# A change to a kernel

A Trainium2 kernel in Tile for eight cores. Each change is traced through the code before it is run; then its result is given, and at the end why.

## The inputs

From the reference program:

~~~python
D_MODEL = 1024
BATCH = 1
SEQ = 256
DEPTH = 2
N_EVEN = (DEPTH + 1) // 2
N_ODD = DEPTH // 2
EPS = 1e-6
GRID_W = 64
MEM_LEN = 256
MEM_HEADS = 4
MEM_HEAD_DIM = 64
MEM_WIDTH = MEM_HEADS * MEM_HEAD_DIM
NA_HEADS = 12
NA_HEAD_DIM = 64
NA_WIDTH = NA_HEADS * NA_HEAD_DIM
NA_WIN_ROWS = 8
NA_WIN_COLS = 16
NA_QBLOCK = 16
NA_BAND = 32
GLA_HEADS = 4
GLA_DK = 96
GLA_DV = 192
GLA_KW = GLA_HEADS * GLA_DK
GLA_VW = GLA_HEADS * GLA_DV
GLA_GATE_RANK = 16
GLA_GATE_NORM = 16.0
GLA_CHUNK = 64
D_FF = 2816
N_EXPERTS = 8
TOP_K = 2
D_FF_EXPERT = 3584
MOE_BLOCK = 256
MIX_WIDTH = NA_WIDTH + MEM_WIDTH
EVEN_IN = 3 * NA_WIDTH + MEM_WIDTH
ODD_IN = 2 * GLA_KW + 2 * GLA_VW + 2 * GLA_GATE_RANK + MEM_WIDTH
kernel_name = "hybrid_natten_gla_moe_encoder"
_drawn_inputs = setup_float32
def setup_float32(seed: int = 0) -> dict:
    key = jax.random.key(0)
    ks = iter(jax.random.split(key, 32))
    D = D_MODEL
    def nrm(shape, scale):
        return scale * jax.random.normal(next(ks), shape, jnp.float32)
    def gain(shape):
        return 1.0 + nrm(shape, 0.02)
    return {
        "x": nrm((BATCH, SEQ, D), 1.0),
        "mem": nrm((BATCH, MEM_LEN, D), 1.0),
        "even_norm1": gain((N_EVEN, D)),
        "even_w_in": nrm((N_EVEN, D, EVEN_IN), D ** -0.5),
        "even_rpb": nrm((N_EVEN, NA_HEADS, 2 * NA_WIN_ROWS - 1, 2 * NA_WIN_COLS - 1), 0.2),
        "even_w_out": nrm((N_EVEN, MIX_WIDTH, D), MIX_WIDTH ** -0.5),
        "even_norm2": gain((N_EVEN, D)),
        "even_w_gate": nrm((N_EVEN, D, D_FF), D ** -0.5),
        "even_w_up": nrm((N_EVEN, D, D_FF), D ** -0.5),
        "even_w_down": nrm((N_EVEN, D_FF, D), D_FF ** -0.5),
        "odd_norm1": gain((N_ODD, D)),
        "odd_w_in": nrm((N_ODD, D, ODD_IN), D ** -0.5),
        "odd_w_gk_fwd": nrm((N_ODD, GLA_GATE_RANK, GLA_KW), GLA_GATE_RANK ** -0.5),
        "odd_b_gk_fwd": nrm((N_ODD, GLA_KW), 0.1),
        "odd_w_gk_bwd": nrm((N_ODD, GLA_GATE_RANK, GLA_KW), GLA_GATE_RANK ** -0.5),
        "odd_b_gk_bwd": nrm((N_ODD, GLA_KW), 0.1),
        "odd_g_norm": gain((N_ODD, GLA_DV)),
        "odd_w_out": nrm((N_ODD, MIX_WIDTH, D), MIX_WIDTH ** -0.5),
        "odd_norm2": gain((N_ODD, D)),
        "odd_w_router": nrm((N_ODD, D, N_EXPERTS), D ** -0.5),
        "odd_w_gate": nrm((N_ODD, N_EXPERTS, D, D_FF_EXPERT), D ** -0.5),
        "odd_w_up": nrm((N_ODD, N_EXPERTS, D, D_FF_EXPERT), D ** -0.5),
        "odd_w_down": nrm((N_ODD, N_EXPERTS, D_FF_EXPERT, D), D_FF_EXPERT ** -0.5),
        "mem_norm": gain((D,)),
        "w_mem_kv": nrm((D, 2 * MEM_WIDTH), D ** -0.5),
        "final_norm": gain((D,)),
    }
def setup_float32(seed=0):
    import zlib
    import numpy as np
    out = dict(_drawn_inputs(seed))
    spreads = {}
    factors = {'even_norm1': 2.964,
     'odd_b_gk_fwd': 17.678,
     'mem_norm': 8.0,
     'final_norm': 21.973,
     'even_norm2': 5.982,
     'odd_w_gk_fwd': 7.024,
     'odd_w_gk_bwd': 8.0,
     'odd_b_gk_bwd': 8.0,
     'odd_g_norm': 59.508,
     'odd_norm2': 8.0,
     'odd_norm1': 2.762}
    for name, (base, spread) in spreads.items():
        noise = np.random.default_rng([zlib.crc32(name.encode()), seed]).standard_normal(out[name].shape)
        drawn = base * np.exp(spread * noise) if base else spread * noise
        out[name] = __import__('jax').numpy.asarray(drawn.astype(out[name].dtype))
    for name, factor in factors.items():
        out[name] = (out[name] * factor).astype(out[name].dtype)
    return out
def setup_inputs():
    return {k: jnp.asarray(v).astype(jnp.bfloat16) for k, v in setup_float32(0).items()}
~~~

## The kernel

This version passes the check below. Parts that the changes do not touch are left out, as marked.

~~~python
from concourse import mybir
import concourse.bass as bass
import numpy as np
A = mybir.AluOpType
F = mybir.ActivationFunctionType
AX = mybir.AxisListType
bf = mybir.dt.bfloat16
f32 = mybir.dt.float32
i32 = mybir.dt.int32
hp = mybir.dt.float16
ALL = ("core_a", "core_b", "hbm")
GROUPS = [list(range(8))]
EPS = 1e-6
# ... lines 14 to 26 left out
def _const_table():
# ... lines 28 to 30 left out
    ident = np.eye(128)
# ... lines 32 to 36 left out
    first, second = (p < 64)[None, :], (p >= 64)[None, :]
    Mf = np.where(second, (row >= 64) & (row <= col), 0.0) - np.where(first, (row > col) & (row < 64), 0.0)
    Mb = np.where(first, (row >= col) & (row < 64), 0.0) - np.where(second, (row >= 64) & (row < col), 0.0)
    tf = np.concatenate([(row > col) * 1.0, Mf, (row <= col) * 1.0], 1) / 16
    tb = np.concatenate([(row >= col) * 1.0, Mb, (row < col) * 1.0], 1) / 16
    anti = ((c64[:, None] == c64[None, :]) & (p[:, None] % 64 + p[None, :] % 64 == 63)) * 1.0
    parts = dict(ident=ident, anti=anti, mask=mask, below=below, fwd=fwd, tf=tf, tb=tb)
# ... lines 44 to 49 left out
def kernel(tc, ins, outs):
    nc = tc.nc
    V, S, T, G, SP = nc.vector, nc.scalar, nc.tensor, nc.gpsimd, nc.sync
    import ml_dtypes
    table, offs = _const_table()
    ctab = nc.inline_tensor(table.astype(ml_dtypes.bfloat16), name="ctab")
    ds = bass.ds
# ... lines 57 to 60 left out
    with es:
        P = es.enter_context(tc.sbuf_pool(name="persist", bufs=1))
        pp = es.enter_context(tc.psum_pool(name="ps", bufs=1))
        def bank(dt=f32):
            n = 512 if dt == f32 else 1024
            return pp.tile([128, n], dt, name="b", tag="b", bufs=8)
        wg = P.tile([128, 8, 3584], bf, name="wg")
        wu = P.tile([128, 8, 3584], bf, name="wu")
        cst = P.tile([128, table.shape[1]], bf, name="cst")
        C = {k: cst[:, a:b] for k, (a, b) in offs.items()}
        ident = C["ident"]
        identh = P.tile([128, 128], hp, name="identh")
        idf = P.tile([128, 128], f32, name="idf")
        onesh = P.tile([128, 1], hp, name="onesh")
        ones16 = P.tile([128, 128], bf, name="ones16")
        ones = P.tile([128, 1], bf, name="ones")
        iota = P.tile([128, 256], bf, name="iota")
        epsc = P.tile([128, 1], f32, name="epsc")
        G.memset(onesh[:], 1.0)
        G.memset(ones[:], 1.0)
        G.memset(epsc[:], EPS)
        G.memset(ones16[:], 1.0 / 16)
        G.iota(iota[:], pattern=[[1, 256]], base=0, channel_multiplier=0, allow_small_or_imprecise_dtypes=True)
        EXP_LN, EXP_TANH = "natural_log_exp_and_others", "exp_and_others"
        def small(n, name, dt=f32):
            return P.tile([128, n], dt, name=name)
        def rsqrt(ss, n, mul, name, keep=False):
            x = small(n, name + "x")
            y = small(n, name + "y")
            V.tensor_scalar(x[:], ss, mul, EPS, op0=A.mult, op1=A.add)
            G.tensor_tensor(y[:], x[:], mhalf[:, 0:n], op=A.pow)
            return x if keep else None, y
        mhalf = small(2, "mhalf")
        G.memset(mhalf[:], -0.5)
        def rsqrt_act(ss, mul, name):
            x, y = small(2, name + "x"), small(2, name + "y")
            S.activation(x[:], ss, F.Ln, bias=epsc[:], scale=mul)
            S.activation(y[:], x[:], F.Exp, scale=-0.5)
            return y
        def exchange(dst, src, pattern, kind="repeat", then=()):
            with tc.collective(replica_groups=GROUPS, shared_outs=[dst], sems=1) as cc:
                (recv,) = cc.sems
                inc = cc.remote_dma_broadcast_einops(dst, src, remote_sem=recv, **{kind: pattern})
                for d in then:
                    tc.keep_in_program_order(G.memset(d, 0.0))
# ... lines 106 to 112 left out
        def gate_of(n):
            return [d[0:1, 0, 0:1] for d, _ in chunks[:n]]
        def load_chunks(n):
            for d, s_ in chunks[:n]:
                SP.dma_start(out=d, in_=s_)
            del chunks[:n]
        Ectx = contextlib.ExitStack()
        E = Ectx.enter_context(tc.sbuf_pool(name="early", bufs=1))
        E1ctx = contextlib.ExitStack()
        E1 = E1ctx.enter_context(tc.sbuf_pool(name="stage1", bufs=1))
        ordered.enter_context(tc.manual_schedule(engines={ET.PE, ET.DVE, ET.Activation, ET.SP}))
        x = ins["x"]
        mem = ins["mem"]
# ... lines 126 to 131 stand in the diff
        pidv = V.partition_id()
# ... lines 133 to 147 stand in the diff
        SP.dma_start(out=wkv[:, :, 64:128], in_=wmv[:, :, ds(jj * 64 + 256, 64)])
        w1 = wu[:, :, 2816:3584]
        win = ins["even_w_in"][0].rearrange("(k p) n -> p k n", p=128)
        SP.dma_start(out=w1[:, :, 0:256], in_=win[:, :, ds(jj * 192, 256)])
        SP.dma_start(out=w1[:, :, 256:512], in_=win[:, :, ds(jj * 192 + 768, 256)])
        bias = E1.tile([128, 3, 4, 64], bf, name="bias")
        rpb = ins["even_rpb"]
        for qr in range(2):
            for a_ in range(4):
                off = (jj * 45 + 7 - hf * 2 - qr + a_) * 31 - 48
                src = bass.AP(rpb, off, [[1, 64], [465, 3], [1, 64]])
                SP.dma_start(out=bias[qr * 64:(qr + 1) * 64, :, a_, :], in_=src)
        SP.dma_start(out=w1[:, :, 512:768], in_=win[:, :, ds(jj * 192 + 1536, 256)])
        SP.dma_start(out=w1[:, :, 192:256], in_=win[:, :, ds(jj * 64 + 2304, 64)])
        SP.dma_start(out=cst[:, 320:], in_=ctab[:, 320:])
        xo = E1.tile([128, 2, 128], bf, name="xo")
        SP.dma_start(out=xo[:], in_=x[0].rearrange("(t p) d -> p t d", p=128)[:, :, ds(pid * 128, 128)])
        wo1 = E.tile([128, 4, 2, 128], bf, name="wo1")
        w_o = ins["even_w_out"][0]
        SP.dma_start(out=wo1[:, :, 0, :], in_=w_o[0:768, :].rearrange("(j r) n -> r j n", j=4)[0:128])
        SP.dma_start(out=wo1[0:64, :, 1, :], in_=w_o[0:768, :].rearrange("(j r) n -> r j n", j=4)[128:192])
        SP.dma_start(out=wo1[64:128, :, 1, :], in_=w_o[768:1024, :].rearrange("(j r) n -> r j n", j=4))
        wgu = E.tile([128, 8, 704], bf, name="wgu")
        SP.dma_start(out=wgu[:, :, 0:352], in_=ins["even_w_gate"][0].rearrange("(k p) n -> p k n", p=128))
        SP.dma_start(out=wgu[:, :, 352:704], in_=ins["even_w_up"][0].rearrange("(k p) n -> p k n", p=128))
        wd = E.tile([128, 3, 1024], bf, name="wd")
        wdv = ins["even_w_down"][0]
        def load_down():
# ... lines 176 to 181 stand in the diff
            SP.dma_start(out=wi[:, :, 96:128], in_=woin[:, :, 2304:2336])
            SP.dma_start(out=wi[:, :, 0:96], in_=woin[:, :, ds(jj * 96 + 384, 96)])
            SP.dma_start(out=wi[:, :, 128:224], in_=woin[:, :, ds(jj * 96, 96)])
            SP.dma_start(out=wi[:, :, 224:288], in_=woin[:, :, ds(jj * 64 + 2336, 64)])
        def load_odd1():
            SP.dma_start(out=wi[:, :, 288:384], in_=woin[:, :, ds(pid * 96 + 1536, 96)])
            SP.dma_start(out=wi[:, :, 384:640], in_=woin[:, :, ds(jj * 192 + 768, 256)])
        wgk = E.tile([128, 192], bf, name="wgk")
        G.memset(wgk[96:128, :], 0.0)
        bgk = E.tile([128, 192], bf, name="bgk")
        gnb = E.tile([128, 96], bf, name="gnb")
        wo2 = E.tile([128, 8, 128], bf, name="wo2")
        w_o2 = ins["odd_w_out"][0]
        wr = P.tile([128, 8], bf, name="wr")
        g4own = P.tile([128, 1], bf, name="g4own")
        gfin = P.tile([128, 128], bf, name="gfin")
        def load_odd2():
            SP.dma_start(out=wgk[96:112, 0:96], in_=ins["odd_w_gk_fwd"][0][:, ds(jj * 96, 96)])
            SP.dma_start(out=wgk[112:128, 96:192], in_=ins["odd_w_gk_bwd"][0][:, ds(jj * 96, 96)])
            SP.dma_start(out=bgk[:, 0:96], in_=ins["odd_b_gk_fwd"][0, ds(jj * 96, 96)].partition_broadcast(128))
            SP.dma_start(out=bgk[:, 96:192], in_=ins["odd_b_gk_bwd"][0, ds(jj * 96, 96)].partition_broadcast(128))
            SP.dma_start(out=gnb[:], in_=ins["odd_g_norm"][0, ds(hf * 96, 96)].partition_broadcast(128))
            SP.dma_start(out=wo2[0:96], in_=w_o2[0:768, :].rearrange("(r p) n -> p r n", p=96))
            SP.dma_start(out=wo2[96:128], in_=w_o2[768:1024, :].rearrange("(r p) n -> p r n", p=32))
            SP.dma_start(out=wr[:], in_=ins["odd_w_router"][0][ds(pid * 128, 128), :])
            SP.dma_start(out=g4own[:], in_=ins["odd_norm2"][0, ds(pid * 128, 128)].unsqueeze(1))
            SP.dma_start(out=gfin[:], in_=ins["final_norm"][ds(pid * 128, 128)].partition_broadcast(128))
        zz = E.tile([128, 512], bf, name="zz")
        G.memset(zz[:], 0.0)
        def warm(n):
            b = bank()
            for _ in range(n):
                T.matmul(b[:], zz[:, 0:128], zz[:], start=True, stop=True)
        warm(6)
        pg = bank(bf)
        gT = P.tile([128, 40], f32, name="gT")
        T.transpose(pg[:, 0:40], graw[:], ident[0:40, 0:40])
        sx, smm = small(2, "sx"), small(2, "smm")
        ux = E1.tile([128, 2, 1024], hp, name="ux")
        um = E1.tile([128, 2, 1024], hp, name="um")
        S.activation(ux[:, 0, :], x_sb[:, 0, :], F.Square, accum_out=sx[:, 0:1])
        V.tensor_copy(identh[:], ident)
        V.scalar_tensor_tensor(ux[:, 1, :], x_sb[:, 1, :], 1.0, x_sb[:, 1, :], op0=A.mult, op1=A.mult, accum_out=sx[:, 1:2])
        rx = rsqrt_act(sx[:], 1.0 / 1024, "rx")
        for t in range(2):
            S.activation(um[:, t, :], mem_sb[:, t, :], F.Square, accum_out=smm[:, t:t + 1])
        rm = rsqrt_act(smm[:], 1.0 / 1024, "rm")
# ... lines 229 to 253 stand in the diff
        kT = E1.tile([128, 2, 256], hp, name="kT")
        v1 = E1.tile([128, 2, 192], hp, name="v1")
# ... lines 256 to 277 stand in the diff
            o = sc[u % 2][:, (u // 2) * 256:(u // 2) * 256 + 256]
            if u < 3:
                T.matmul(o, C["anti"], bias[:, u].rearrange("p a k -> p (a k)"), start=True, stop=False)
                T.matmul(o, qT[lo:lo + 64, ti, :], kT[lo:lo + 64, ti, :], start=False, stop=True)
            else:
                T.matmul(o, qT[64:128, 1, :], kmT[64:128, :], start=True, stop=True)
        LO, TI = (0, 64, 0, 64), (0, 0, 1, 1)
        nmx, sm, rc = small(4, "nmx"), small(4, "sm"), small(4, "rc")
        Pm = E1.tile([128, 4, 256], hp, name="Pm")
        PT = E1.tile([128, 4, 2, 128], hp, name="PT")
        def soft(u):
            s_ = sc[u % 2][:, (u // 2) * 256:(u // 2) * 256 + 256]
            V.tensor_reduce(nmx[:, u:u + 1], s_, axis=AX.X, op=A.max, negate=True)
            S.activation(Pm[:, u, :], s_, F.Exp, bias=nmx[:, u:u + 1], scale=1.0, accum_out=sm[:, u:u + 1])
        def norm_p(u):
            V.reciprocal(rc[:, u:u + 1], sm[:, u:u + 1])
            V.tensor_scalar(Pm[:, u, :], Pm[:, u, :], rc[:, u:u + 1], None, op0=A.mult)
        score(0)
        score(1)
        score(2)
# ... lines 298 to 303 stand in the diff
                T.matmul(pv[:, t * 192:(t + 1) * 192], uT[:, k, t * 128:(t + 1) * 128], w1[:, k, 512:704], start=k == 0, stop=k == 7)
        pkm = bank()
        for k in range(8):
            T.matmul(pkm[64:128, 0:256], wkv[:, k, 0:64], memT[:, k, :], start=k == 0, stop=k == 7)
# ... lines 308 to 311 left out
        for t in range(2):
            for k in range(8):
                T.matmul(pvm[:, t * 64:(t + 1) * 64], memT[:, k, t * 128:(t + 1) * 128], wkv[:, k, 64:128], start=k == 0, stop=k == 7)
        S.activation(v1[:].rearrange("p a b -> p (a b)"), pv[:, 0:384], F.Copy)
        S.copy(vm[:].rearrange("p a b -> p (a b)"), pvm[:, 0:128])
        G.tensor_copy(vmo[:], vm[:, :, ds(G.snap(G.partition_id() % 2) * 32, 32)])
        ptr = [bank(hp), bank(hp)]
        for u in range(4):
# ... lines 320 to 323 left out
            if u % 2:
                (S.copy, V.tensor_copy)[u // 2](PT[:, u - 1:u + 1].rearrange("p u a b -> p (u a b)"), ptr[u // 2][:, 0:512])
# ... lines 326 to 331 left out
        mix1 = E1.tile([128, 256], hp, name="mix1")
        V.tensor_copy(mix1[:], po[:, 0:256])
        ev1 = E.tile([128, 8, 256], hp, name="ev1", tag="ev", bufs=2)
        exchange(ev1[:], mix1[:], "R p f -> S p R f", then=[wi[0:1, 0, 96:97]])
        load_odd0()
        G.tensor_copy(idf[:], ident)
# ... lines 338 to 343 stand in the diff
        for j in range(4):
            for ft in range(2):
                T.matmul(ph[:, 0:256].rearrange("p (t f) -> p t f", t=2), wo1[:, j, ft, :],
                         ev1[:, 2 * j:2 * j + 2, ft * 128:(ft + 1) * 128], start=False, stop=(j == 3 and ft == 1))
        h1 = P.tile([128, 256], f32, name="h1", tag="hA")
        h1b = E.tile([128, 256], hp, name="h1b")
        S.copy(h1b[:], ph[:, 0:256])
        V.tensor_copy(h1[:], ph[:, 0:256])
        ev2 = E.tile([128, 8, 256], hp, name="ev2", tag="ev", bufs=2)
        exchange(ev2[:], h1b[:], "R p f -> S p R f", then=[wd[0:1, 0, 0:1]])
# ... lines 354 to 360 stand in the diff
        S.preload_act_table_set(EXP_TANH)
        def stat_T(ev, name):
            sq = E2.tile([128, 8, 256], hp, name="sqT", tag="big", bufs=2)
            V.tensor_tensor(sq[:, 0:5, :], ev[:, 0:5, :], ev[:, 0:5, :], op=A.mult)
            S.activation(sq[:, 5:8, :], ev[:, 5:8, :], F.Square)
            b = bank()
            for t in range(2):
                for k in range(8):
                    T.matmul(b[:, t:t + 1], sq[:, k, t * 128:(t + 1) * 128], onesh[:], start=k == 0, stop=k == 7)
            return b
        pgt = [bank(), bank()]
# ... lines 372 to 380 stand in the diff
            T.matmul(put[1][:, 0:352], ev2[:, k, 128:256], wguh[:, k, 352:704], start=k == 0, stop=k == 7)
        r2h, r2c = small(2, "r2h"), small(2, "r2c")
        V.tensor_scalar(r2h[:], r2[:], 0.5, None, op0=A.mult)
        V.tensor_tensor(r2c[:], r2h[:], r2[:], op=A.mult)
        hT = E2.tile([128, 3, 256], hp, name="hT")
        for t in range(2):
            th = E2.tile([128, 352], f32, name="th", tag="th", bufs=2)
            hid = E2.tile([128, 352], hp, name="hid", tag="hid", bufs=2)
            S.activation(th[:], pgt[t][:, 0:352], F.Tanh, scale=r2h[:, t:t + 1])
            V.scalar_tensor_tensor(th[:], th[:], 1.0, pgt[t][:, 0:352], op0=A.add, op1=A.mult)
            V.scalar_tensor_tensor(hid[:], put[t][:, 0:352], r2c[:, t:t + 1], th[:], op0=A.mult, op1=A.mult)
            b = bank(hp)
            T.transpose(b[:, 0:128], hid[:, 0:128], identh[:])
            T.transpose(b[:, 128:256], hid[:, 128:256], identh[:])
# ... lines 395 to 400 stand in the diff
            b = bank()
            for f in range(2):
# ... lines 403 to 414 stand in the diff
        for r in range(8):
            T.matmul(pd[:, 0:256], identh[:], rcv1[:, r, :], start=r == 0, stop=r == 7)
        V.tensor_tensor(h2b[:], pd[:, 0:256], h1[:], op=A.add)
        V.tensor_tensor(h2[:], pd[:, 0:256], h1[:], op=A.add)
# ... lines 419 to 454 stand in the diff
        G.tensor_tensor(r3s[:], r3[:], r3[:], op=A.mult)
# ... lines 456 to 491 stand in the diff
            b = E2.tile([96, 256], bf, name="em%d" % d)
            S.activation(a[:], pF[d][0:96, :], F.Exp)
            S.activation(b[:], pF[d][0:96, 128:384], F.Exp, scale=-1.0)
# ... lines 495 to 502 stand in the diff
        for d in range(2):
            a, b = ep[d], em[d]
            m = V.tensor_tensor
            m(a[:, 128:384], a[:, 128:384], qT2[:], op=A.mult)
            m(a[:, 0:128], a[:, 0:128], (kT2, qT2)[d][:, 0:128], op=A.mult)
            m(b[:], b[:], kT2[:], op=A.mult)
            m(a[:, 384:512], a[:, 384:512], (qT2, kT2)[d][:, 128:256], op=A.mult)
# ... lines 510 to 518 left out
                T.matmul(pX[:, 128:256], a[:, 0:128], a[:, 384:512], start=True, stop=True)
            else:
                T.matmul(pX[:, 256:384], a[:, 384:512], a[:, 0:128], start=True, stop=True)
# ... lines 522 to 527 stand in the diff
        pt = bank(hp)
        for t in range(2):
            for kt in range(2):
                T.transpose(pt[:, t * 256 + kt * 128:t * 256 + (kt + 1) * 128], P2[:, t, kt * 128:(kt + 1) * 128], identh[:])
        po2 = bank()
        for t in range(2):
            for s in range(2):
                T.matmul(po2[:, t * 192:(t + 1) * 192], AT[:, s * 256 + t * 128:s * 256 + (t + 1) * 128], v2[:, s, :], start=s == 0, stop=False)
            for h in range(2):
                r = slice(h * 64, h * 64 + 64)
# ... lines 538 to 543 stand in the diff
                T.matmul(pom[:, t * 32:(t + 1) * 32], PT2[:, t, kt * 128:(kt + 1) * 128], vmo[:, kt, :], start=kt == 0, stop=kt == 1)
        so, xo2, ro = small(2, "so"), small(2, "xo2"), small(2, "ro")
        junk = E2.tile([128, 192], bf, name="junk", tag="junk", bufs=2)
        for t in range(2):
            S.activation(junk[:], po2[:, t * 192:(t + 1) * 192], F.Square, accum_out=so[:, t:t + 1])
        V.scalar_tensor_tensor(xo2[:], so[:], 1.0 / 192, ex3[:], op0=A.mult, op1=A.add)
        S.activation(xo2[:], xo2[:], F.Ln)
        S.activation(ro[:], xo2[:], F.Exp, scale=-0.5)
        mix2 = E2.tile([128, 2, 128], bf, name="mix2")
# ... lines 553 to 555 left out
        for t in range(2):
            V.scalar_tensor_tensor(mix2[:, t, 0:96], po2[:, ds(hfv * 96 + t * 192, 96)], ro[:, t:t + 1], gg[:, t, :], op0=A.mult, op1=A.mult)
            T.transpose(pm[:, t * 128:(t + 1) * 128], mix2[:, t, :], ident)
        mixT = E2.tile([128, 256], bf, name="mixT")
        V.tensor_copy(mixT[:], pm[:, 0:256])
        ev5 = E.tile([128, 8, 256], bf, name="ev5", tag="ev", bufs=2)
# ... lines 562 to 567 stand in the diff
        h3T = P.tile([128, 256], f32, name="h3T", tag="hA")
        V.tensor_tensor(h3T[:], pT3[:, 0:256], h2[:], op=A.add)
        ph3 = bank()
        for t in range(2):
            T.transpose(ph3[:, t * 128:(t + 1) * 128], h3T[:, t * 128:(t + 1) * 128], idf[:])
# ... lines 573 to 583 stand in the diff
        for t in range(2):
            T.matmul(plg[:, 16 + t:17 + t], sq3[:, t * 128:(t + 1) * 128], ones[:, 0:1], start=True, stop=True)
        V.tensor_copy(pay[:, 128:PAY], plg[:, 0:18])
        V.tensor_copy(h3[:].rearrange("p a b -> p (a b)"), ph3[:, 0:256])
        junk3 = P.tile([128, 128], bf, name="junk3")
        E2ctx.close()
        Ectx.close()
        Lp = es.enter_context(tc.sbuf_pool(name="late", bufs=1, reuse_waits="tile"))
        ev6 = Lp.tile([128, 8, PAY], f32, name="ev6", tag="ev6")
        exchange(ev6[:], pay[:], "R p f -> S p R f", then=gate_of(len(chunks)))
        load_chunks(len(chunks))
        wdn = [Lp.tile([128, 4, 1024], bf, name="wdn%d" % c) for c in range(7)]
        wds = ins["odd_w_down"][0, 0].rearrange("(m p) n -> p m n", p=128)
        for c in range(7):
# ... lines 598 to 647 stand in the diff
        y = Lp.tile([96, 1024], bf, name="y")
        GwT = Lp.tile([96, 256], bf, name="GwT")
        def expert_pass(o, n, first):
            for h in range(2):
                b = bank()
# ... lines 653 to 660 stand in the diff
                uv = bu[:, 0:4 * n].rearrange("p (s c) -> p s c", s=4)
                for m in range(4):
# ... lines 663 to 669 left out
                th = Lp.tile([128, 4, 96], f32, name="the", tag="the", bufs=2)
                S.activation(th[:, :, 0:n], gv, F.Tanh, scale=0.5)
                V.scalar_tensor_tensor(th[:, :, 0:n], th[:, :, 0:n], 1.0, gv, op0=A.add, op1=A.mult)
                V.scalar_tensor_tensor(hidE[:, c * 4:(c + 1) * 4, 0:n], uv, 0.5, th[:, :, 0:n], op0=A.mult, op1=A.mult)
            pgw = bank(bf)
            for t in range(2):
                T.transpose(pgw[0:n, t * 128:(t + 1) * 128], Gw[:, t, o:o + n], ident)
            S.copy(GwT[0:n, :], pgw[0:n, 0:256])
            bd = [bank(), bank()]
            for c in range(7):
                for f in range(8):
                    bv = bd[f // 4][:, (f % 4) * n:(f % 4 + 1) * n]
# ... lines 682 to 694 stand in the diff
                    dst = part[:, t, h * 4:(h + 1) * 4, :].rearrange("p a b -> p (a b)")
                    if first:
                        (S.copy if t else V.tensor_copy)(dst, b[:])
                    else:
                        V.tensor_tensor(dst, b[:], dst, op=A.add)
        expert_pass(0, NB, True)
        ordered.close()
        cv = nc.values_load(cnt[0:1, 0:1], min_val=0, max_val=256)
        with tc.If(cv > NB, preferred_fallthrough_block=False):
# ... lines 704 to 709 stand in the diff
        for r in range(8):
            T.matmul(p4[:, 0:256], ident, rcv[:, r].rearrange("p a b -> p (a b)"), start=r == 0, stop=r == 7)
        h4 = Lp.tile([128, 2, 128], f32, name="h4")
        V.tensor_tensor(h4[:].rearrange("p a b -> p (a b)"), p4[:, 0:256], h3[:].rearrange("p a b -> p (a b)"), op=A.add)
        pay2 = Lp.tile([128, 130], f32, name="pay2")
        V.tensor_tensor(pay2[:, 0:128].bitcast(bf).rearrange("p (a b) -> p a b", a=2), h4[:], gfin[:].unsqueeze(1).to_broadcast([128, 2, 128]), op=A.mult)
        pf2 = pay2[:, 128:130]
        for t in range(2):
            S.activation(junk3[:], h4[:, t, :], F.Square, accum_out=pf2[:, t:t + 1])
        ev8 = Lp.tile([128, 8, 130], f32, name="ev8", tag="ev6")
        exchange(ev8[:], pay2[:], "R p f -> S p R f")
# ... lines 721 to 727 stand in the diff
        SP.dma_start(out=out[0, 0:128, :], in_=ob[:, 0].rearrange("p a b -> p (a b)"))
        V.tensor_scalar(ob[:, 1], e8[:, 1], rF[:, 1:2], None, op0=A.mult)
        S.dma_start(out=out[0, 128:256, :], in_=ob[:, 1].rearrange("p a b -> p (a b)"))
~~~

## The check

Each version is built for the chip and then run in the instruction-level simulator with its race detector on. The run must end, and the outputs must be finite and agree with the reference within bounds. A version can fail by a data race, a semaphore race, a deadlock, NaN or inf, wrong values, a read of memory that it has not written, or a refusal by the build. The simulator fills memory that was never written with NaN and refuses most reads of bytes that still belong to an earlier tile. Tile gives a tile its slot at its first write; tiles of one tag take their slots in the order in which the code first writes them, while other ready work may be reordered; a deadlock over slots is found when the kernel is built.

## Change 1, to the kernel above

~~~diff
--- before.py
+++ after.py
@@ -126,6 +126,9 @@
         x_sb = E1.tile([128, 2, 1024], bf, name="x_sb")
         SP.dma_start(out=x_sb[:, 0, :], in_=x[0, 0:128, :])
         SP.dma_start(out=x_sb[:, 1, :], in_=x[0, 128:256, :])
+        SP.dma_start(out=cst[:, 0:320], in_=ctab[:, 0:320])
+        mem_sb = E1.tile([128, 2, 1024], bf, name="mem_sb")
+        SP.dma_start(out=mem_sb[:], in_=mem[0].rearrange("(t p) d -> p t d", p=128))
         pid = SP.partition_id()
         jj = SP.snap(pid // 2)
         hf = SP.snap(pid % 2)
@@ -133,15 +136,12 @@
         hfv = V.snap(pidv % 2)
         pidp = T.partition_id()
         hfp = T.snap(pidp % 2)
-        S.dma_start(out=cst[:, 0:320], in_=ctab[:, 0:320])
-        mem_sb = E1.tile([128, 2, 1024], bf, name="mem_sb")
-        S.dma_start(out=mem_sb[:], in_=mem[0].rearrange("(t p) d -> p t d", p=128))
+        S.preload_act_table_set(EXP_LN)
         graw = E1.tile([40, 128], bf, name="graw")
         S.dma_start(out=graw[0:8, :], in_=ins["even_norm1"][0].rearrange("(k p) -> k p", p=128))
         S.dma_start(out=graw[32:40, :], in_=ins["mem_norm"].rearrange("(k p) -> k p", p=128))
         for i, n in enumerate(["even_norm2", "odd_norm1", "odd_norm2"]):
             S.dma_start(out=graw[8 + i * 8:16 + i * 8, :], in_=ins[n][0].rearrange("(k p) -> k p", p=128))
-        S.preload_act_table_set(EXP_LN)
         wkv = E1.tile([128, 8, 128], bf, name="wkv")
         wmv = ins["w_mem_kv"].rearrange("(k p) n -> p k n", p=128)
         SP.dma_start(out=wkv[:, :, 0:64], in_=wmv[:, :, ds(jj * 64, 64)])
@@ -176,6 +176,7 @@
             for i in range(3):
                 n = 96 if i == 2 else 128
                 SP.dma_start(out=wd[0:n, i, :], in_=wdv[i * 128:i * 128 + n, :])
+        load_chunks(2)
         wi = E.tile([128, 8, 640], bf, name="wi")
         woin = ins["odd_w_in"][0].rearrange("(k p) n -> p k n", p=128)
         def load_odd0():
@@ -229,25 +230,22 @@
         for t in range(2):
             V.tensor_scalar(ux[:, t, :], x_sb[:, t, :], rx[:, t:t + 1], None, op0=A.mult)
         V.tensor_copy(gT[:], pg[:, 0:40])
-        def transposed(u, gcol, name, first):
+        def transposed(u, gcol, name):
             uT = E1.tile([128, 8, 256], hp, name=name)
-            b = None
             for g in range(4):
-                if g % 2 == 0:
-                    b = bank(hp)
+                b = bank(hp)
                 for t in range(2):
                     for k in range(2):
-                        o = (g % 2) * 512 + k * 256 + t * 128
+                        o = k * 256 + t * 128
                         T.transpose(b[:, o:o + 128], u[:, t, (2 * g + k) * 128:(2 * g + k + 1) * 128], identh[:])
-                o = (g % 2) * 512
-                if g % 2 == first:
-                    V.tensor_tensor(uT[:, 2 * g:2 * g + 2, :], b[:, o:o + 512].rearrange("p (k f) -> p k f", k=2),
+                if g % 2 == 0:
+                    V.tensor_tensor(uT[:, 2 * g:2 * g + 2, :], b[:, 0:512].rearrange("p (k f) -> p k f", k=2),
                                     gT[:, gcol + 2 * g:gcol + 2 * g + 2].unsqueeze(2).to_broadcast([128, 2, 256]), op=A.mult)
                 else:
                     for k in range(2):
-                        S.activation(uT[:, 2 * g + k, :], b[:, o + k * 256:o + (k + 1) * 256], F.Copy, scale=gT[:, gcol + 2 * g + k:gcol + 2 * g + k + 1])
+                        S.activation(uT[:, 2 * g + k, :], b[:, k * 256:(k + 1) * 256], F.Copy, scale=gT[:, gcol + 2 * g + k:gcol + 2 * g + k + 1])
             return uT
-        uT = transposed(ux, 0, "uT", 0)
+        uT = transposed(ux, 0, "uT")
         for t in range(2):
             V.tensor_scalar(um[:, t, :], mem_sb[:, t, :], rm[:, t:t + 1], None, op0=A.mult)
         qT = E1.tile([128, 2, 128], hp, name="qT")
@@ -256,22 +254,21 @@
         kmT = P.tile([128, 256], hp, name="kmT")
         vm = P.tile([128, 2, 64], hp, name="vm")
         vmo = P.tile([128, 2, 32], hp, name="vmo")
-        pq, pk = bank(), bank()
+        pq, pk, pq2, pk2 = bank(), bank(), bank(), bank()
         for k in range(8):
             T.matmul(pq[:, 0:128], w1[:, k, 0:128], uT[:, k, ds(hfp * 128, 128)], start=k == 0, stop=k == 7)
         S.activation(qT[:, 0, :], pq[:, 0:128], F.Copy, scale=0.125)
         for k in range(8):
             T.matmul(pk[:, 0:256], w1[:, k, 256:384], uT[:, k, :], start=k == 0, stop=k == 7)
         V.tensor_copy(kT[:, 0, :], pk[:, 0:256])
-        memT = transposed(um, 32, "memT", 1)
         V.tensor_tensor(bias[:].rearrange("p h a k -> p (h a) k"), bias[:].rearrange("p h a k -> p (h a) k"),
                         C["mask"].unsqueeze(1).to_broadcast([128, 12, 64]), op=A.add)
         for k in range(8):
-            T.matmul(pk[0:64, 256:512], w1[:, k, 384:448], uT[:, k, :], start=k == 0, stop=k == 7)
-        for k in range(8):
-            T.matmul(pq[:, 128:256], w1[:, k, 128:256], uT[:, k, ds(hfp * 128, 128)], start=k == 0, stop=k == 7)
-        V.tensor_copy(kT[0:64, 1, :], pk[0:64, 256:512])
-        S.activation(qT[:, 1, :], pq[:, 128:256], F.Copy, scale=0.125)
+            T.matmul(pk2[0:64, 0:256], w1[:, k, 384:448], uT[:, k, :], start=k == 0, stop=k == 7)
+        V.tensor_copy(kT[0:64, 1, :], pk2[0:64, 0:256])
+        for k in range(8):
+            T.matmul(pq2[:, 0:128], w1[:, k, 128:256], uT[:, k, ds(hfp * 128, 128)], start=k == 0, stop=k == 7)
+        S.activation(qT[:, 1, :], pq2[:, 0:128], F.Copy, scale=0.125)
         sc = [bank(), bank()]
         def score(u):
             lo, ti = LO[u], TI[u]
@@ -298,6 +295,7 @@
         soft(0)
         soft(1)
         soft(2)
+        memT = transposed(um, 32, "memT")
         pv = bank()
         for t in range(2):
             for k in range(8):
@@ -338,6 +336,7 @@
         wguh, wih = (w[:].bitcast(hp) for w in (wgu, wi))
         for k in range(8):
             V.tensor_scalar(wguh[:, k, :], wgu[:, k, :], gT[:, 8 + k:9 + k], None, op0=A.mult)
+        warm(6)
         ph = bank()
         for t in range(2):
             T.matmul(ph[:, t * 128:(t + 1) * 128], xo[:, t, :], ident, start=t == 0, stop=False)
@@ -354,7 +353,8 @@
         load_down()
         load_odd1()
         load_odd2()
-        load_chunks(1)
+        load_chunks(2)
+        warm(8)
         E1ctx.close()
         E2ctx = contextlib.ExitStack()
         E2 = E2ctx.enter_context(tc.sbuf_pool(name="stage2", bufs=1, reuse_waits="tile"))
@@ -372,9 +372,10 @@
         put = [bank(), bank()]
         for k in range(8):
             T.matmul(pgt[0][:, 0:352], ev2[:, k, 0:128], wguh[:, k, 0:352], start=k == 0, stop=k == 7)
+        bst2 = stat_T(ev2, "r2")
+        _, r2 = rsqrt(bst2[:, 0:2], 2, 1.0 / 1024, "r2")
         for k in range(8):
             T.matmul(put[0][:, 0:352], ev2[:, k, 0:128], wguh[:, k, 352:704], start=k == 0, stop=k == 7)
-        _, r2 = rsqrt(stat_T(ev2, "r2")[:, 0:2], 2, 1.0 / 1024, "r2")
         for k in range(8):
             T.matmul(pgt[1][:, 0:352], ev2[:, k, 128:256], wguh[:, k, 0:352], start=k == 0, stop=k == 7)
         for k in range(8):
@@ -395,6 +396,8 @@
             T.transpose(b[0:96, 256:384], hid[:, 256:352], identh[:])
             V.tensor_copy(hT[:, 0:2, t * 128:(t + 1) * 128], b[:, 0:256].rearrange("p (a f) -> p a f", a=2))
             S.copy(hT[0:96, 2, t * 128:(t + 1) * 128], b[0:96, 256:384])
+        for k in range(8):
+            V.tensor_scalar(wih[:, k, :], wi[:, k, :], gT[:, 16 + k:17 + k], None, op0=A.mult)
         S.preload_act_table_set(EXP_LN)
         part1 = E2.tile([128, 8, 256], hp, name="part1", tag="big", bufs=2)
         for q in range(4):
@@ -403,12 +406,11 @@
                 for i in range(3):
                     kk = 96 if i == 2 else 128
                     T.matmul(b[:, f * 256:(f + 1) * 256], wd[0:kk, i, (2 * q + f) * 128:(2 * q + f + 1) * 128], hT[0:kk, i, :], start=i == 0, stop=i == 2)
-            (V.tensor_copy, S.copy)[q % 2](part1[:, 2 * q:2 * q + 2, :].rearrange("p a b -> p (a b)"), b[:])
-        for k in range(8):
-            V.tensor_scalar(wih[:, k, :], wi[:, k, :], gT[:, 16 + k:17 + k], None, op0=A.mult)
+            (S.copy, V.tensor_copy)[q % 2](part1[:, 2 * q:2 * q + 2, :].rearrange("p a b -> p (a b)"), b[:])
         rcv1 = E2.tile([128, 8, 256], hp, name="rcv1", tag="big", bufs=2)
         exchange(rcv1[:], part1[:], "R p S f -> S p R f", kind="rearrange", then=gate_of(1))
         load_chunks(1)
+        warm(7)
         h2 = P.tile([128, 256], f32, name="h2")
         h2b = E2.tile([128, 256], hp, name="h2b")
         pd = bank()
@@ -419,36 +421,32 @@
         ev4 = E.tile([128, 8, 256], hp, name="ev4", tag="ev", bufs=2)
         exchange(ev4[:], h2b[:], "R p f -> S p R f", then=gate_of(4))
         load_chunks(4)
+        warm(7)
         pkz = bank()
         for k in range(8):
             T.matmul(pkz[:, 0:256], wih[:, k, 0:128], ev4[:, k, :], start=k == 0, stop=k == 7)
+        zT = E2.tile([128, 256], hp, name="zT")
+        kT2 = E2.tile([96, 256], hp, name="kT2")
+        qT2 = E2.tile([96, 256], hp, name="qT2")
         bst = stat_T(ev4, "r3")
-        pq3 = bank()
-        for k in range(8):
-            T.matmul(pq3[0:96, 0:256], wih[:, k, 128:224], ev4[:, k, :], start=k == 0, stop=k == 7)
-        zT = E2.tile([128, 256], hp, name="zT")
-        S.copy(zT[96:128, :], pkz[96:128, 0:256])
+        V.tensor_copy(zT[96:128, :], pkz[96:128, 0:256])
+        pz2 = bank()
+        for t in range(2):
+            T.matmul(pz2[:, t * 192:(t + 1) * 192], zT[96:128, t * 128:(t + 1) * 128], wgk[96:128, :], start=True, stop=True)
         r3 = rsqrt_act(bst[:, 0:2], 1.0 / 1024, "r3")
         ex3 = small(2, "ex3")
-        kT2 = E2.tile([96, 256], hp, name="kT2")
-        qT2 = E2.tile([96, 256], hp, name="qT2")
         V.tensor_copy(kT2[:], pkz[0:96, 0:256])
-        V.tensor_scalar(ex3[:], bst[:, 0:2], EPS / 1024, EPS * EPS, op0=A.mult, op1=A.add)
-        pz2 = bank()
-        for t in range(2):
-            T.matmul(pz2[:, t * 192:(t + 1) * 192], zT[96:128, t * 128:(t + 1) * 128], wgk[96:128, :], start=True, stop=True)
         pqm = bank()
         for k in range(8):
             T.matmul(pqm[64:128, 0:256], wih[:, k, 224:288], ev4[:, k, :], start=k == 0, stop=k == 7)
-        pB = bank()
-        for t in range(2):
-            for k in range(8):
-                T.matmul(pB[:, t * 96:(t + 1) * 96], ev4[:, k, t * 128:(t + 1) * 128], wih[:, k, 288:384], start=k == 0, stop=k == 7)
+        pq3 = bank()
+        for k in range(8):
+            T.matmul(pq3[0:96, 0:256], wih[:, k, 128:224], ev4[:, k, :], start=k == 0, stop=k == 7)
         z = E2.tile([128, 2, 192], f32, name="z")
+        az = E2.tile([128, 2, 192], f32, name="az")
         for t in range(2):
             V.scalar_tensor_tensor(z[:, t, :], pz2[:, t * 192:(t + 1) * 192], r3[:, t:t + 1], bgk[:], op0=A.mult, op1=A.add)
-        az = E2.tile([128, 2, 192], f32, name="az")
-        S.activation(az[:], z[:], F.Abs)
+            S.activation(az[:, t, :], z[:, t, :], F.Abs)
         S.activation(az[:], az[:], F.Exp, scale=-1.0)
         S.activation(az[:], az[:], F.Ln, bias=1.0)
         r3s, r3q = small(2, "r3s"), small(2, "r3q")
@@ -456,36 +454,36 @@
         G.tensor_scalar(r3q[:], r3[:], 0.125, None, op0=A.mult)
         qmT = E2.tile([128, 256], hp, name="qmT")
         V.tensor_copy(qmT[64:128, :], pqm[64:128, 0:256])
-        tg = E2.tile([128, 2, 96], f32, name="tg")
-        sg = E2.tile([128, 2, 96], f32, name="sg")
-        gg = E2.tile([128, 2, 96], f32, name="gg")
-        for t in range(2):
-            V.tensor_scalar(sg[:, t, :], pB[:, t * 96:(t + 1) * 96], r3[:, t:t + 1], -80.0, op0=A.mult, op1=A.max)
         nm2, sm2, rc2 = small(2, "nm2"), small(2, "sm2"), small(2, "rc2")
         P2 = E2.tile([128, 2, 256], hp, name="P2")
         PT2 = E2.tile([128, 2, 256], hp, name="PT2")
         s2 = bank()
         for t in range(2):
             T.matmul(s2[:, t * 256:(t + 1) * 256], qmT[64:128, t * 128:(t + 1) * 128], kmT[64:128, :], start=True, stop=True)
+        V.tensor_reduce(nm2[:], s2[:].rearrange("p (t k) -> p t k", t=2), axis=AX.X, op=A.max, negate=True)
+        V.tensor_tensor(nm2[:], nm2[:], r3q[:], op=A.mult)
+        lg = E2.tile([128, 2, 192], hp, name="lg")
+        for t in range(2):
+            V.scalar_tensor_tensor(lg[:, t, :], z[:, t, :], 0.0, az[:, t, :], op0=A.min, op1=A.subtract)
+        for t in range(2):
+            S.activation(P2[:, t, :], s2[:, t * 256:(t + 1) * 256], F.Exp, bias=nm2[:, t:t + 1], scale=r3q[:, t:t + 1], accum_out=sm2[:, t:t + 1])
         V.tensor_scalar(qT2[:], pq3[0:96, 0:256], 96.0 ** -0.5, None, op0=A.mult)
-        lg = E2.tile([128, 2, 192], hp, name="lg")
-        for t in range(2):
-            V.scalar_tensor_tensor(lg[:, t, :], z[:, t, :], 0.0, az[:, t, :], op0=A.min, op1=A.subtract)
-        S.activation(tg[:], sg[:], F.Exp, scale=-1.0)
-        S.activation(tg[:], tg[:], F.Ln, bias=1.0)
-        S.activation(tg[:], tg[:], F.Exp, scale=-1.0)
-        G.tensor_tensor(gg[:], tg[:], sg[:], op=A.mult)
-        G.tensor_tensor(gg[:], gg[:], gnb[:].unsqueeze(1).to_broadcast([128, 2, 96]), op=A.mult)
+        V.tensor_scalar(ex3[:], bst[:, 0:2], EPS / 1024, EPS * EPS, op0=A.mult, op1=A.add)
+        pv2 = bank()
+        for t in range(2):
+            for k in range(8):
+                T.matmul(pv2[:, t * 192:(t + 1) * 192], ev4[:, k, t * 128:(t + 1) * 128], wih[:, k, 384:576], start=k == 0, stop=k == 7)
+        tg = E2.tile([128, 2, 96], f32, name="tg")
+        sg = E2.tile([128, 2, 96], f32, name="sg")
+        gg = E2.tile([128, 2, 96], f32, name="gg")
         pF = [bank(), bank()]
         for d, tri in enumerate((C["tf"], C["tb"])):
             for t in range(2):
                 T.matmul(pF[d][0:96, t * 256:(t + 1) * 256], lg[:, t, d * 96:(d + 1) * 96], tri[:, t * 128:t * 128 + 256], start=True, stop=True)
-        pv2 = bank()
+        pB = bank()
         for t in range(2):
             for k in range(8):
-                T.matmul(pv2[:, t * 192:(t + 1) * 192], ev4[:, k, t * 128:(t + 1) * 128], wih[:, k, 384:576], start=k == 0, stop=k == 7)
-        V.tensor_reduce(nm2[:], s2[:].rearrange("p (t k) -> p t k", t=2), axis=AX.X, op=A.max, negate=True)
-        V.tensor_tensor(nm2[:], nm2[:], r3q[:], op=A.mult)
+                T.matmul(pB[:, t * 96:(t + 1) * 96], ev4[:, k, t * 128:(t + 1) * 128], wih[:, k, 288:384], start=k == 0, stop=k == 7)
         ep, em = [], []
         for d in range(2):
             a = E2.tile([96, 512], bf, name="ep%d" % d)
@@ -495,8 +493,6 @@
             ep.append(a)
             em.append(b)
         v2 = E2.tile([128, 2, 192], hp, name="v2")
-        S.activation(P2[:, 0, :], s2[:, 0:256], F.Exp, bias=nm2[:, 0:1], scale=r3q[:, 0:1], accum_out=sm2[:, 0:1])
-        S.activation(P2[:, 1, :], s2[:, 256:512], F.Exp, bias=nm2[:, 1:2], scale=r3q[:, 1:2], accum_out=sm2[:, 1:2])
         for t in range(2):
             S.activation(v2[:, t, :], pv2[:, t * 192:(t + 1) * 192], F.Copy, scale=r3s[:, t:t + 1])
         pX, pY = bank(), bank()
@@ -522,6 +518,11 @@
         AT = E2.tile([128, 768], bf, name="AT")
         YT = E2.tile([128, 2, 64], bf, name="YT")
         S.copy(AT[:, 128:384], pX[:, 128:384])
+        for t in range(2):
+            V.tensor_scalar(sg[:, t, :], pB[:, t * 96:(t + 1) * 96], r3[:, t:t + 1], -80.0, op0=A.mult, op1=A.max)
+        S.activation(tg[:], sg[:], F.Exp, scale=-1.0)
+        S.activation(tg[:], tg[:], F.Ln, bias=1.0)
+        S.activation(tg[:], tg[:], F.Exp, scale=-1.0)
         for a_ in range(2):
             V.tensor_tensor(AT[:, a_ * 384:a_ * 384 + 128], pX[:, a_ * 384:a_ * 384 + 128], C["fwd"], op=A.mult)
         V.tensor_tensor(YT[:], pY[:, 0:128].rearrange("p (a b) -> p a b", a=2), C["below"].unsqueeze(1).to_broadcast([128, 2, 64]), op=A.mult)
@@ -538,6 +539,8 @@
                 T.matmul(po2[r, t * 192:(t + 1) * 192], YT[r, t, :], v2[r, t, :], start=False, stop=True)
         V.tensor_copy(PT2[:].rearrange("p a b -> p (a b)"), pt[:, 0:512])
         V.reciprocal(rc2[:], sm2[:])
+        V.tensor_tensor(gg[:], tg[:], sg[:], op=A.mult)
+        V.tensor_tensor(gg[:], gg[:], gnb[:].unsqueeze(1).to_broadcast([128, 2, 96]), op=A.mult)
         pom = bank()
         for t in range(2):
             for kt in range(2):
@@ -562,6 +565,9 @@
         exchange(ev5[:], mixT[:], "R p f -> S p R f", then=gate_of(1))
         load_chunks(1)
         S.preload_act_table_set(EXP_TANH)
+        wrs = P.tile([128, 8], f32, name="wrs")
+        V.tensor_scalar(wrs[:], wr[:], g4own[:], None, op0=A.mult)
+        warm(7)
         pT3 = bank()
         for c in range(8):
             T.matmul(pT3[:, 0:256], wo2[:, c, :], ev5[:, c, :], start=c == 0, stop=c == 7)
@@ -573,11 +579,9 @@
         h3 = P.tile([128, 2, 128], f32, name="h3")
         PAY = 128 + 18
         pay = P.tile([128, PAY], f32, name="pay")
-        wrs = P.tile([128, 9], f32, name="wrs")
-        G.tensor_scalar(wrs[:, 0:8], wr[:], g4own[:], None, op0=A.mult)
         sq3 = P.tile([128, 256], bf, name="sq3")
         S.activation(sq3[:], h3T[:], F.Square)
-        S.copy(pay[:, 0:128].bitcast(bf), ph3[:, 0:256])
+        S.copy(pay[:, 0:128].bitcast(hp), ph3[:, 0:256])
         plg = bank()
         for t in range(2):
             T.matmul(plg[:, t * 8:(t + 1) * 8], h3T[:, t * 128:(t + 1) * 128], wrs[:, 0:8], start=True, stop=True)
@@ -598,50 +602,51 @@
             SP.dma_start(out=wdn[c][:], in_=wds[:, c * 4:(c + 1) * 4, :])
         fs = small(18, "fs")
         V.tensor_reduce(fs[:], ev6[:, :, 128:PAY].rearrange("p r f -> p f r"), axis=AX.X, op=A.add)
-        _, r4 = rsqrt(fs[:, 16:18], 2, 1.0 / 1024, "r4")
-        u3 = Lp.tile([128, 2, 8, 128], bf, name="u3", tag="u3")
-        hv = ev6[:, :, 0:128].bitcast(bf).rearrange("p r (t f) -> p t r f", t=2)
-        V.tensor_scalar(u3[:, 0], hv[:, 0], r4[:, 0:1], None, op0=A.mult)
-        S.activation(u3[:, 1], hv[:, 1], F.Copy, scale=r4[:, 1:2])
+        hv = ev6[:, :, 0:128].bitcast(hp).rearrange("p r (t f) -> p t r f", t=2)
         m8 = small(16, "m8")
         le = small(2, "le")
         mv = m8[:].rearrange("p (t e) -> p t e", t=2)
         for t in range(2):
             V.max(m8[:, t * 8:(t + 1) * 8], fs[:, t * 8:(t + 1) * 8])
         V.tensor_copy(le[:].unsqueeze(2), fs[:, 0:16].rearrange("p (t e) -> p t e", t=2)[:, :, ds(pidv, 1)])
-        sel = small(2, "sel")
-        V.tensor_tensor(sel[:], le[:], mv[:, :, 1], op=A.is_ge)
         selb = small(2, "selb", bf)
-        V.tensor_copy(selb[:], sel[:])
+        V.tensor_tensor(selb[:], le[:], mv[:, :, 1], op=A.is_ge)
+        SU = C["tb"][:, 256:384]
         pps = bank()
-        SU = C["tb"][:, 256:384]
         T.matmul(pps[:, 0:1], SU, selb[:, 0:1], start=True, stop=True)
         T.matmul(pps[:, 1:2], SU, selb[:, 1:2], start=True, stop=False)
         T.matmul(pps[:, 1:2], ones16[:], selb[:, 0:1], start=False, stop=True)
         T.matmul(pps[:, 2:3], ones16[:], selb[:, 0:1], start=True, stop=False)
         T.matmul(pps[:, 2:3], ones16[:], selb[:, 1:2], start=False, stop=True)
+        _, r4 = rsqrt(fs[:, 16:18], 2, 1.0 / 1024, "r4")
+        sel = small(2, "sel")
+        V.tensor_copy(sel[:], selb[:])
         pos = small(2, "pos")
         V.tensor_scalar(pos[:], pps[:, 0:2], 16.0, None, op0=A.mult)
+        selr = small(2, "selr")
+        V.tensor_tensor(selr[:], sel[:], r4[:], op=A.mult)
+        Gm = Lp.tile([128, 2, 256], hp, name="Gm")
+        for t in range(2):
+            V.tensor_scalar(Gm[:, t, :], iota[:], pos[:, t:t + 1], selr[:, t:t + 1], op0=A.is_equal, op1=A.mult)
         cnt = small(1, "cnt", i32)
-        V.tensor_scalar(cnt[:], pps[:, 2:3], 16.0, None, op0=A.mult)
-        Gm = Lp.tile([128, 2, 256], bf, name="Gm")
-        for t in range(2):
-            V.tensor_scalar(Gm[:, t, :], iota[:], pos[:, t:t + 1], sel[:, t:t + 1], op0=A.is_equal, op1=A.mult)
         ed = small(4, "ed")
-        V.tensor_tensor(ed[:, 0:2], le[:], mv[:, :, 0], op=A.subtract)
-        V.tensor_tensor(ed[:, 2:4], mv[:, :, 1], mv[:, :, 0], op=A.subtract)
-        V.tensor_scalar(ed[:], ed[:], 0.0, None, op0=A.min)
-        V.tensor_tensor(ed[:, 0:2], ed[:, 0:2], r4[:], op=A.mult)
-        V.tensor_tensor(ed[:, 2:4], ed[:, 2:4], r4[:], op=A.mult)
-        S.activation(ed[:], ed[:], F.Exp)
         wt = small(2, "wt")
-        V.tensor_scalar(wt[:], ed[:, 2:4], 1.0, None, op0=A.add)
-        V.reciprocal(wt[:], wt[:])
-        V.tensor_tensor(wt[:], wt[:], ed[:, 0:2], op=A.mult)
         Gw = Lp.tile([128, 2, 256], bf, name="Gw")
-        for t in range(2):
-            V.tensor_scalar(Gw[:, t, :], Gm[:, t, :], wt[:, t:t + 1], None, op0=A.mult)
-        part = Lp.tile([128, 2, 8, 128], bf, name="part", tag="ev6")
+        def routing_weight():
+            V.tensor_scalar(cnt[:], pps[:, 2:3], 16.0, None, op0=A.mult)
+            V.tensor_tensor(ed[:, 0:2], le[:], mv[:, :, 0], op=A.subtract)
+            V.tensor_tensor(ed[:, 2:4], mv[:, :, 1], mv[:, :, 0], op=A.subtract)
+            V.tensor_scalar(ed[:], ed[:], 0.0, None, op0=A.min)
+            V.tensor_tensor(ed[:, 0:2], ed[:, 0:2], r4[:], op=A.mult)
+            V.tensor_tensor(ed[:, 2:4], ed[:, 2:4], r4[:], op=A.mult)
+            S.activation(ed[:], ed[:], F.Exp)
+            V.tensor_scalar(wt[:], ed[:, 2:4], 1.0, None, op0=A.add)
+            V.reciprocal(wt[:], wt[:])
+            V.tensor_tensor(wt[:], wt[:], ed[:, 0:2], op=A.mult)
+            V.tensor_tensor(wt[:], wt[:], sel[:], op=A.mult)
+            for t in range(2):
+                V.tensor_scalar(Gw[:, t, :], iota[:], pos[:, t:t + 1], wt[:, t:t + 1], op0=A.is_equal, op1=A.mult)
+        part = Lp.tile([128, 2, 8, 128], bf, name="part", tag="ob")
         XT = Lp.tile([128, 8, 96], bf, name="XT")
         hidE = Lp.tile([128, 28, 96], bf, name="hidE", tag="hidE")
         yT = Lp.tile([128, 8, 96], bf, name="yT")
@@ -653,8 +658,10 @@
                 bv = b[:, 0:4 * n].rearrange("p (s c) -> p s c", s=4)
                 for s in range(4):
                     for t in range(2):
-                        T.matmul(bv[:, s, :], u3[:, t, h * 4 + s, :], Gm[:, t, o:o + n], start=t == 0, stop=t == 1)
+                        T.matmul(bv[:, s, :], hv[:, t, h * 4 + s, :], Gm[:, t, o:o + n], start=t == 0, stop=t == 1)
                 V.tensor_tensor(XT[:, h * 4:(h + 1) * 4, 0:n], bv, gT[:, 24 + h * 4:28 + h * 4].unsqueeze(2).to_broadcast([128, 4, n]), op=A.mult)
+            if first:
+                routing_weight()
             for c in range(7):
                 bg, bu = bank(), bank()
                 gv = bg[:, 0:4 * n].rearrange("p (s c) -> p s c", s=4)
@@ -682,13 +689,16 @@
                     for m in range(4):
                         T.matmul(bv, wdn[c][:, m, f * 128:(f + 1) * 128], hidE[:, c * 4 + m, 0:n],
                                  start=c == 0 and m == 0 and f % 4 == 0, stop=c == 6 and m == 3 and f % 4 == 3)
-            py = [bank(bf), bank(bf)]
             for h in range(2):
-                (V.tensor_copy, S.copy)[h](yT[:, h * 4:(h + 1) * 4, 0:n], bd[h][:, 0:4 * n].rearrange("p (s c) -> p s c", s=4))
-                for s in range(4):
-                    T.transpose(py[h][0:n, s * 128:(s + 1) * 128], yT[:, h * 4 + s, 0:n], ident)
-                (V.tensor_copy, S.copy)[h](y[0:n, h * 512:(h + 1) * 512], py[h][0:n, 0:512])
-            for h in range(2):
+                py = bank(bf)
+                for g in range(2):
+                    e = V.tensor_copy if g else S.copy
+                    f0 = h * 4 + g * 2
+                    e(yT[:, f0:f0 + 2, 0:n], bd[h][:, 2 * g * n:2 * (g + 1) * n].rearrange("p (s c) -> p s c", s=2))
+                    for s in range(2):
+                        T.transpose(py[0:n, (2 * g + s) * 128:(2 * g + s + 1) * 128], yT[:, f0 + s, 0:n], ident)
+                V.tensor_copy(y[0:n, h * 512:h * 512 + 256], py[0:n, 0:256])
+                S.copy(y[0:n, h * 512 + 256:h * 512 + 512], py[0:n, 256:512])
                 for t in range(2):
                     b = bank()
                     T.matmul(b[:], GwT[0:n, t * 128:(t + 1) * 128], y[0:n, h * 512:(h + 1) * 512], start=True, stop=True)
@@ -704,6 +714,7 @@
             expert_pass(NB, OVER[0], False)
             with tc.If(cv > NB + OVER[0]):
                 expert_pass(NB + OVER[0], OVER[1], False)
+        S.preload_act_table_set(EXP_LN)
         rcv = Lp.tile([128, 8, 2, 128], bf, name="rcv", tag="hidE")
         exchange(rcv[:], part[:], "R p t S f -> S p R t f", kind="rearrange")
         p4 = bank()
@@ -721,7 +732,7 @@
         fs2 = small(2, "fs2")
         V.tensor_reduce(fs2[:], ev8[:, :, 128:130].rearrange("p r f -> p f r"), axis=AX.X, op=A.add)
         rF = rsqrt_act(fs2[:], 1.0 / 1024, "rF")
-        ob = Lp.tile([128, 2, 8, 128], bf, name="ob", tag="u3")
+        ob = Lp.tile([128, 2, 8, 128], bf, name="ob", tag="ob")
         e8 = ev8[:, :, 0:128].bitcast(bf).rearrange("p r (t f) -> p t r f", t=2)
         out = outs[0]
         V.tensor_scalar(ob[:, 0], e8[:, 0], rF[:, 0:1], None, op0=A.mult)
~~~

### Trace

1. Hunks in order.
 - Start: `cst[:, 0:320]` and `mem_sb` DMAs move from ACT to SP; EXP_LN preload earlier.
 - `load_chunks(2)` before `wi`; later `load_chunks(1)` becomes 2.
 - `transposed`: one bank per g, fixed V/S split.
 - `pq2`, `pk2` get banks of their own; `memT` moves after `soft(2)`.
 - `warm` calls added (6, 8, 7, 7, 7).
 - `bst2`/r2 moves before put[0]; `wih` scaling moves before `part1`; copy engines swap.
 - The block after ev4 is reordered (zT, pz2, pq3, P2, pv2, pB, sg, tg, gg).
 - `wrs` goes to V, 8 columns; `pay` is bitcast to fp16.
 - `u3` goes away; `hv` feeds PE; `Gm` is fp16 and carries r4; `routing_weight` is deferred; `part` moves from tag ev6 to ob, `ob` from u3 to ob.
 - Tail of `expert_pass`: one `py` per h. EXP_LN preload after the If.

2. Start. `cst` and `mem_sb` have one writer each, before ident, `x_sb` statistics and um read them. The first PE reader, `T.transpose(pg...ident[0:40, 0:40])`, has a tracked dependency on the SP DMA. `mem` is bound just above. Nothing lost.

3. Chunks. The list is in left-out lines. The printed lines show that gate and load counts still agree in each pair: `gate_of(1)`/1, `gate_of(4)`/4, `gate_of(1)`/1, the rest/rest. Could the two early chunks overwrite `w1 = wu[:, :, 2816:3584]` before its matmuls? The bounds are not printed; the printed lines give no evidence of it. Later chunks over w1 are ordered by Tile's access history.

4. `transposed`. g=0: o = 0,128 for k=0 and 256,384 for k=1, V multiplies b[:, 0:512]. g=1: S copies 0:256 and 256:512 into uT 2, 3. g=3: u columns 6*128 to 8*128, S writes 6, 7. All eight k rows are written. The bank is fp16 with 1024 columns, and u and identh are fp16, so transpose dtypes agree. Four banks, each released by one engine's reads.

5. Stage 1 banks. PE order: pq, pk, pk2, pq2, sc0, sc1, four for memT, pv, pkm, pvm, ptr twice, po. Does memT starve? At that point only sc1 outlives soft; the four q/k banks are freed by copies that stand before soft on S and V, and each needs only PE work already issued. Later: sc1, pv, pkm, pvm, ptr0, ptr1, po, at most 7.

6. warm. `zz` lives in E; the last `warm(7)` stands before `Ectx.close()`. Its bank has PE writes only and start=True each time, so no partial sum of another bank is touched.

7. FFN. PE: pgt0, bst2, put0, pgt1, put1: five banks. Does PE wait for V that waits for PE? sq depends on ev2 alone, and r2 follows on V and G; V next waits on pgt[t], no cycle. `big` with two slots: sqT, part1, rcv1, sqT; each third user needs an earlier one already read. `wih` scaling reads wi 0:640, whose odd0 and odd1 DMAs are issued on SP before, none waiting on this V work. The in-place pass over wi finishes before ev4's matmuls by dependency.

8. Block after ev4. zT is written by V from pkz[96:128] before pz2. V order: sq, zT, kT2, z (pz2, r3), qmT, nm2 (s2, r3q by G), lg (az by S), qT2, ex3. S order: sq, r3, Abs, Exp, Ln, P2 (nm2). Cycle question: nm2 on V precedes lg and needs s2, which PE issues after pq3 with qmT only; P2 on S comes after az, which needs z alone. Closed. All names (tg, sg, gg, ex3, P2) are created before use.

9. Banks there: pkz, bst, pz2, pqm, pq3, s2, pv2 make seven; pF0 is eight, and pF1, pB follow. The first release is the kT2 copy of pkz, then z frees pz2, qmT frees pqm, all before lg, on which pF waits anyway. Exp frees pF, v2 frees pv2 before pX. pB stays until sg, before V's AT products; with pX, pY, pt, po2 that is five. pB needs no engine behind pX. gg is finished on V before mix2; tg uses S after the AT copy, with no wait on V's later work.

10. `wrs` on V: bf16 input, `g4own` a bf16 [P,1] scalar. The Trainium skill's vector engine page says a [P,1] scalar is read at its own dtype and converted on load, so it is legal. wr and g4own come from `load_odd2`, earlier on SP. Only wrs[:, 0:8] is read, so the dropped ninth column is harmless.

11. fp16 payload. Does h3 exceed 65504? h2 already travels as fp16; the odd branch has gain about 60 times a gate of a few, projected with unit-scale weights, giving hundreds. Seen as float32, a finite fp16 upper half cannot have bits 14 to 7 all ones, so no NaN appears. Size: 256 fp16 in 128 float words, matching `hv`.

12. Gather. Old: (h*r4) times 0/1. New: h times (iota==pos)*sel*r4, same sum, r4 about 0.01 and normal in fp16. `hv[:, t, s, :]` is 128 contiguous elements; both operands fp16. Gw: old Gm*wt; new iota==pos times wt*sel; equal, as unselected rows have sel 0. selb holds 0/1 exactly in bf16.

13. `routing_weight` runs in the first pass only, before pgw reads Gw and before `values_load(cnt...)`. pps holds one bank through two gather banks. sel and r4 exist by then. Exp lies in the tanh set, per the Trainium skill's ScalarE page.

14. Slots. Can peers write ev8 while hv is still read in the If? ev8's first write comes after ev6's last reader in Tile's records, and the collective's ready signal tells peers. part is sent by the rcv exchange before ob is written; ob depends on ev8, later. Order in each tag: ev6 then ev8, part then ob. Bytes: one 4096 slot (u3) becomes one 4096 slot (ob).

15. Tail. h=1, g=1: f0=6, bd columns 2n to 4n, yT 6:8, py columns 256:512. y gets 512:768 by V and 768:1024 by S, all of it before the matmul. S and V on one bank are serialized by Tile. Live: bd two, py, b. The final preload touches only tables; Ln ran at the end without it earlier.

16. Weighing: no printed line opens a fault. The riskiest new access is PE reading ev6 through the nested Ifs, with ev8 in that slot; it is closed by the shared tag "ev6" and the ready signal. The bank count after ev4 comes second and closes through copies that precede every waiter. Remaining doubt lies in the unseen chunk bounds. The forecast is that it passes.

Verdict before the run: it passes the check (chance of passing: 86 in 100).

### Result

The version passed the check.

## Why change 1 passed

A near version deadlocked:

~~~text
concourse.bass_interp.DeadlockException: Deadlock detected!
Tile rcv_3354 (needed by I-3355, InstRemoteDMABroadcastHostgenTriggerAnt from kernel.py::101) is waiting for a slot of tag 'hidE' of pool 'late' (bufs=1); all of that tag's slots are held by hidE_1009.
Tile part_1007 (needed by I-1777, InstTensorCopy from kernel.py::707) is waiting for a slot of tag 'ev6' of pool 'late' (bufs=1); all of that tag's slots are held by ev6_948.
If the tiles on a line above must be live at the same time, raise bufs= for their tag or give some of them another tag.
[cut]
~~~

From that version to this one:

~~~diff
--- before.py
+++ after.py
@@ -647,5 +647,5 @@
             for t in range(2):
                 V.tensor_scalar(Gw[:, t, :], iota[:], pos[:, t:t + 1], wt[:, t:t + 1], op0=A.is_equal, op1=A.mult)
-        part = Lp.tile([128, 2, 8, 128], bf, name="part", tag="ev6")
+        part = Lp.tile([128, 2, 8, 128], bf, name="part", tag="ob")
         XT = Lp.tile([128, 8, 96], bf, name="XT")
         hidE = Lp.tile([128, 28, 96], bf, name="hidE", tag="hidE")
~~~

The place most easily broken is the slot of `part`. The change removes `u3` and lets PE read `hv`, a view of `ev6`, inside `expert_pass`: `T.matmul(bv[:, s, :], hv[:, t, h * 4 + s, :], ...)`. That pass also runs under `tc.If(cv > NB, ...)` and under the `tc.If(cv > NB + OVER[0])` nested in it, after the first pass has already written `part` through `dst`. So `ev6` must stay live past the first write of `part`.

With `part` still on tag `ev6` (bufs=1) the near version deadlocked: `part_1007` waits for a slot of `ev6`, held by `ev6_948`. The slot cannot be freed, because its later readers stand behind the copy that needs it. The message's other line, `rcv_3354` waiting on `hidE_1009`, likely follows from the same stall, since `hidE` is used again in those later passes.

In this version `part` has tag `ob`, a slot whose only other tile, `ob`, is first written after `ev8` has arrived, hence after `part` was sent. `ev8` keeps tag `ev6`, but its first write follows the last read of `hv`. In the kernel before the change, `part` on `ev6` was safe because the two writes of `u3` and the reduce into `fs` had read everything needed from `ev6` before any expert pass. The rule comes from the message: a tile waits while its tag's slots are held.

On a chip. No chip run of this version is shown, and a pass in the simulator leaves that open.

The trace in hindsight. The forecast was right. Step 14 decided it, though it covers `ev8` against `ev6` and `part` against `ob` and never asks why `part` had to leave tag `ev6`, the one point the near version's deadlock shows.

Step 2 is loose: the `x_sb` statistics read neither `cst` nor `mem_sb`, and the tile `cst` has a second writer, the DMA into `cst[:, 320:]`; neither point touches its conclusion. Step 11 fits the code in "the odd branch has gain about 60 times a gate of a few": `odd_g_norm` is multiplied by 59.508, and `gg` is `tg*sg*gnb`. The size claim "hundreds" was an estimate.

The pass settles the doubts over fp16 range on these inputs, the banks after ev4, and the chunk bounds. Step 3 rested on left-out lines.

To carry over. When a change drops a staging copy and reads the received tile directly, find that tile's new last reader, conditional passes included, and check that no other tile of the same bufs=1 tag is first written before it.
